# A change to a kernel

A Trainium2 kernel in Tile. Each change is traced through the code before it is run; then its result is given, and at the end why.

## The inputs

From the reference program:

~~~python
D_MODEL = 1024
BATCH = 1
SEQ = 1024
DEPTH = 1
CONV_CH = D_MODEL
CONV_WIDTH = 31
N_HEADS = 16
HEAD_DIM = 64
ATTN_DIM = N_HEADS * HEAD_DIM
DILATION_GROUPS = ((128, 1), (512, 4), (2048, 16))
ATTN_BLOCK = 128
D_FF = 2816
FFN_CONV_WIDTH = 3
EPS = 1e-6
SPLITS = (2 * CONV_CH, 2 * CONV_CH + ATTN_DIM, 2 * CONV_CH + 2 * ATTN_DIM, 2 * CONV_CH + 3 * ATTN_DIM)
IN_COLS = 2 * CONV_CH + 3 * ATTN_DIM + 2 * D_MODEL
kernel_name = "hybrid_conformer_conv_dilated_attn_block"
_drawn_inputs = setup_inputs
def setup_inputs(seed: int = 0) -> dict:
    key = jax.random.key(seed)
    ks = jax.random.split(key, 18)
    f32 = jnp.float32
    def nrm(k, shape, scale):
        return jax.random.normal(k, shape, f32) * scale
    return {
        'x': nrm(ks[0], (BATCH, SEQ, D_MODEL), 1.0),
        'norm1_g': 1.0 + nrm(ks[1], (DEPTH, D_MODEL), 0.1),
        'w_in': nrm(ks[2], (DEPTH, D_MODEL, IN_COLS), D_MODEL ** -0.5),
        'gate_b': nrm(ks[3], (DEPTH, 2 * D_MODEL), 0.02),
        'conv_w': nrm(ks[4], (DEPTH, CONV_WIDTH, CONV_CH), CONV_WIDTH ** -0.5),
        'conv_b': nrm(ks[5], (DEPTH, CONV_CH), 0.02),
        'conv_norm_g': 1.0 + nrm(ks[6], (DEPTH, CONV_CH), 0.1),
        'w_conv_out': nrm(ks[7], (DEPTH, CONV_CH, D_MODEL), CONV_CH ** -0.5),
        'q_norm_g': 1.0 + nrm(ks[8], (DEPTH, HEAD_DIM), 0.1),
        'k_norm_g': 1.0 + nrm(ks[9], (DEPTH, HEAD_DIM), 0.1),
        'w_attn_out': nrm(ks[10], (DEPTH, ATTN_DIM, D_MODEL), ATTN_DIM ** -0.5),
        'w_out': nrm(ks[11], (DEPTH, D_MODEL, D_MODEL), D_MODEL ** -0.5),
        'norm2_g': 1.0 + nrm(ks[12], (DEPTH, D_MODEL), 0.1),
        'w_up': nrm(ks[13], (DEPTH, D_MODEL, 2 * D_FF), D_MODEL ** -0.5),
        'ffn_conv_w': nrm(ks[14], (DEPTH, FFN_CONV_WIDTH, 2 * D_FF), FFN_CONV_WIDTH ** -0.5),
        'ffn_conv_b': nrm(ks[15], (DEPTH, 2 * D_FF), 0.02),
        'w_down': nrm(ks[16], (DEPTH, D_FF, D_MODEL), D_FF ** -0.5),
    }
def setup_inputs(seed=0):
    import zlib
    import numpy as np
    out = dict(_drawn_inputs(seed))
    spreads = {}
    factors = {'gate_b': 8.0, 'conv_b': 4.126, 'q_norm_g': 4.121, 'k_norm_g': 3.58, 'ffn_conv_b': 4.043}
    for name, (base, spread) in spreads.items():
        noise = np.random.default_rng([zlib.crc32(name.encode()), seed]).standard_normal(out[name].shape)
        drawn = base * np.exp(spread * noise) if base else spread * noise
        out[name] = __import__('jax').numpy.asarray(drawn.astype(out[name].dtype))
    for name, factor in factors.items():
        out[name] = (out[name] * factor).astype(out[name].dtype)
    return out
~~~

## The kernel

This version passes the check below. Parts that the changes do not touch are left out, as marked.

~~~python
# ... lines 1 to 4 stand in the diff
import concourse.bass as bass
import concourse.bacc as bacc
import concourse.tile as tile
from concourse import mybir
from concourse.bass_utils import run_bass_kernel_spmd
from concourse.masks import make_identity
from concourse._compat import with_exitstack
F32 = mybir.dt.float32
F32R = mybir.dt.float32r
AF = mybir.ActivationFunctionType
ALU = mybir.AluOpType
# ... lines 16 to 18 left out
P = 128
D = 1024
T = 1024
KT = D // P
H = 16
DH = 64
DFF = 2816
FT = DFF // P
CW = 31
# ... lines 28 to 30 left out
WARM = 7
FRONT = (0, 1, 0, 0, 0, 0, 1, 1)
BEHIND = (0, 1, 0, 2, 2, 0, 1, 1)
BACK = 12
READ = 5
DEEP = 2
NEAR_END = 4
VALUES = 6
COPIES = (-1, 0, 1)
APART = (2, 3, 4, 5, 6)
# ... lines 41 to 47 stand in the diff
C_CW = 0
C_CB = C_CW + KT * CW
C_CG = C_CB + KT
C_GB = C_CG + KT
C_FW = C_GB + 2 * KT
C_FB = C_FW + 2 * FT * FW
C_QG = C_FB + 2 * FT
C_KG = C_QG + 1
C_N = C_KG + 1
@with_exitstack
def block_kernel(ctx: ExitStack, tc: tile.TileContext, x, xT, x0, g2, pack, mask,
                 w_first, w_ch, w_qkv, w_co, w_ao, w_o, w_up, w_down, out):
    nc = tc.nc
    act, dve, pool, pe, sp = nc.scalar, nc.vector, nc.gpsimd, nc.tensor, nc.sync
    cst = ctx.enter_context(tc.tile_pool(name="cst", bufs=1))
    wp = ctx.enter_context(tc.tile_pool(name="wp", bufs=1))
    psB = ctx.enter_context(tc.tile_pool(name="psB", bufs=4, space=PSUM))
    pairs_cm = tc.tile_pool(name="psA", bufs=2, space=PSUM)
    psA = [pairs_cm.__enter__()]
    dr = ctx.enter_context(tc.tile_pool(name="dr", bufs=1, space=DRAM))
    def big_ps(name):
        return psA[0].tile([P, T], F32, tag="A", name=name)
    def bank_ps(name):
        return psB.tile([P, 512], F32, tag="B", name=name)
    pk = cst.tile([P, C_N], F32, name="pk")
# ... lines 73 to 77 left out
    def split(hi, lo, src):
        act.activation(hi, src, AF.Copy)
        dve.tensor_tensor(out=lo, in0=src, in1=hi.bitcast(F32), op=ALU.subtract)
    def stage(src, name):
        raw = wp.tile([P, 1024], F32, tag="raw", bufs=4, name=f"raw_{name}")
        sp.dma_start(raw.rearrange("p (a b) -> p a b", a=src.shape[1]) if len(src.shape) == 3 else raw, src)
# ... lines 84 to 89 left out
    def wpiece(src, name, raw=None):
        raw = stage(src, name) if raw is None else raw
# ... lines 92 to 99 left out
    def gemm_half(o, w, actT, half):
        hi, lo = w
        ah, al = actT[0][half], actT[1][half]
        for k in range(KT):
# ... lines 104 to 106 left out
            yield
# ... lines 108 to 128 left out
    def spill(dst, src):
        sp.dma_start(dst.bitcast(F32), src.bitcast(F32))
    def fetch(dst, src):
        sp.dma_start(dst.bitcast(F32), src.bitcast(F32))
    dq, dk = ([dr.tile([P, 2, 4, T], F32R, name=f"{n}{i}") for i in range(2)] for n in ("dq", "dk"))
    dv = [dr.tile([T, 8, P], F32R, name=f"dv{i}") for i in range(2)]
    db12 = [dr.tile([P, 4, 512], F32R, name=f"db12_{i}") for i in range(2)]
    dgate = [dr.tile([P, T], F32, name=f"dgate{i}") for i in range(16)]
    da = dr.tile([P, KT, T], F32, name="da")
    dya = [dr.tile([P, T], F32, name=f"dya{i}") for i in range(8)]
    do_ = dr.tile([KT, 2, P, T], F32, name="do")
    dff = [dr.tile([P, T], F32, name=f"dff{i}") for i in range(FT)]
# ... lines 141 to 145 left out
    count = [0, 0, 0]
    marks = [0, 0]
    def ask_piece(hi, lo, src):
        pieces.append((hi, lo, src, count[2]))
        count[0] += 1
    half_done, highs = [], []
    def piece_low():
        while half_done:
            hi, lo, src = half_done.pop(0)
            dve.tensor_tensor(out=lo, in0=src, in1=hi.bitcast(F32), op=ALU.subtract)
            count[1] += 1
    def piece_high(age=0):
        if pieces and count[2] - pieces[0][3] >= age:
            hi, lo, src, _ = pieces.popleft()
            highs.append(act.activation(hi, src, AF.Copy))
            half_done.append((hi, lo, src))
# ... lines 162 to 165 left out
    def side_steps(hT, da, firsts, seconds):
# ... lines 167 to 175 left out
        def ask_conv(half, k):
# ... lines 177 to 179 left out
            marks[half] = count[0]
        def gate(c, half):
            def go(w):
# ... lines 183 to 189 left out
                steps = gemm_half(gp, w, hT, half)
                for _ in range(KT - 1):
                    yield next(steps)
                next(steps)
                sg = cst.tile([P, 512], F32, tag="f2", bufs=2, name=f"gs_{c}_{half}")
                act.activation(sg, gp, AF.Copy)
                sp.dma_start(dgate[c][:, half * 512 : half * 512 + 512], sg)
                yield
            uses.append((w_ch[16 + c], f"gt{c}", go))
        def conv_out(c, half):
            def go(w):
# ... lines 201 to 203 left out
                steps = gemm_half(yp, w, aT, half)
                for _ in range(KT - 1):
                    yield next(steps)
                next(steps)
                ya = cst.tile([P, 512], F32, tag="f2", bufs=2, name=f"ya_{c}_{half}")
                act.activation(ya, yp, AF.Copy)
                sp.dma_start(dya[c][:, half * 512 : half * 512 + 512], ya)
                yield
            uses.append((w_co[c], f"co{c}", go))
# ... lines 213 to 224 left out
        src = {n: w for w, n, _ in uses}
        last = {n: i for i, (_, n, _) in enumerate(uses)}
        got = {}
        for i, (_, n, go) in enumerate(uses):
            while len(got) < min(len(keys), keys.index(n) + 3):
# ... lines 230 to 233 left out
                got[keys[k]] = w, count[0]
# ... lines 235 to 237 left out
            while count[1] < need:
                one_piece()
            yield from go(w)
    def load_split(dst, src, half, name, ks=range(0, KT, 2)):
# ... lines 242 to 247 left out
    hb1_cm = tc.tile_pool(name="hb1", bufs=1, side="right", reuse_waits="tile")
# ... lines 249 to 253 left out
    pT_cm = tc.tile_pool(name="phT", bufs=1, side="right", reuse_waits="tile")
    pT = pT_cm.__enter__()
    p1_cm = tc.tile_pool(name="ph1", bufs=1)
    p1 = p1_cm.__enter__()
    if True:
# ... lines 259 to 265 left out
        xt_ = [[rooms4[i - 2] if i > 1 and not half else
                p1.tile([P, CW - 1 + T], F32, tag="apad", bufs=9, name=f"xT{half}_{i}") for i in range(4)]
               for half in range(2)]
        xts = [[t[:, 0 if i or half else KT :][:, 0:T].rearrange("p (a b) -> p a b", a=2) for i, t in enumerate(ts)]
# ... lines 270 to 273 left out
        raw0 = [wp.tile([P, 1024], F32, tag="raw", bufs=4, name=f"raw_gv{n}") for n in range(4)]
        def first_weights(k):
            for i, c in enumerate(sides(k)):
                sp.dma_start(of_piece(raw0, k)[:, c],
                             w_first[k].rearrange("p c -> (p c)").rearrange("(i p c) -> i p c", i=len(sides(k)), p=P)[i])
        for k in range(KT):
            if k:
                sp.dma_start(xk(0, k), xT[0, k])
            else:
                sp.dma_start(xt_[0][0][:, 0 : KT + 512], x0)
            first_weights(k)
        xn = [None] * 8
        def natural(tt):
            xn[tt] = rooms[tt - 2] if tt > 1 else p1.tile([P, CW - 1 + T], F32, tag="apad", bufs=9, name=f"xn_{tt}")[:, 0:T]
            return sp.dma_start(xn[tt], x[tt * P : (tt + 1) * P, :])
        for tt in range(4, 8):
            natural(tt)
        for i in range(4):
            sp.dma_start(xts[1][i], xT[1, 2 * i : 2 * i + 2].rearrange("k p t -> p k t"))
        for tt in range(2):
# ... lines 294 to 299 left out
        st1 = p1.tile([P, 2, 8], F32, name="st1")
        fr = p1.tile([P, 8], F32R, name="fr")
        ones_r = p1.tile([P, P], F32R, name="ones_r")
        def squares(tt):
            act.activation(xn[tt], xn[tt], AF.Square, accum_out=st1[:, 0, tt : tt + 1])
# ... lines 305 to 313 left out
        def diagonals(half):
            c = slice(4 * half, 4 * half + 4)
            dgs[half] = [p1.tile([P, 527], F32R, tag="csum", bufs=1, name=f"dg_{half}")[:, 0:512],
                         p1.tile([P, T], F32R, tag="sqacc", bufs=1, name=f"dgl_{half}")[:, 0:512]]
# ... lines 318 to 325 left out
        def high(half, k, scale=None):
            kw = {} if scale is None else {"scale": scale}
            act.activation(hT[0][half][:, k, :], xk(half, k), AF.Copy, **kw)
# ... lines 329 to 343 left out
        def first_split(k):
            raw, hi, lo = (of_piece(t, k) for t in (raw0, *wfirst))
            for c in sides(k):
                act.activation(hi[:, c], raw[:, c], AF.Copy)
# ... lines 348 to 356 left out
        apad = []
        turns = lambda t: t.rearrange("p (m s) -> p s m", s=2)
        apad_room = []
        def padded(c):
            a = p1.tile([P, CW - 1 + T], F32, tag="apad", bufs=9, name=f"apad_{c}")
            apad_room.append(a)
            apad.append(a.rearrange("p (s m) -> p s m", s=2))
            pool.memset(apad[c][:, :, 0:15], 0.0)
        def gated(c, half, raw):
            if half == 0:
                padded(c)
            a = apad[c][:, :, 15 + half * 256 : 15 + half * 256 + 256]
# ... lines 369 to 378 left out
        def banks(c, half, big):
# ... lines 380 to 382 left out
            else:
                glu0[c, half] = [bank_ps(f"glu{n}_{c}_{half}") for n in "gv"]
# ... lines 385 to 387 left out
        with tc.manual_schedule(engines={ENG.Activation, ENG.DVE, ENG.PE}):
# ... lines 389 to 391 left out
            act.activation(bias2, ones[:, 0:KT], AF.Copy)
            act.activation(ones_r, ones, AF.Copy)
# ... lines 394 to 399 left out
            for tt in range(4, 8):
                squares(tt)
# ... lines 402 to 412 left out
            with tc.issue_after(last_x.ins):
                sp.dma_start(pk, pack)
# ... lines 415 to 417 left out
            for k in range(KT):
                high(1, k)
                if 1 < k < 6:
                    squares(k - 2)
# ... lines 422 to 432 left out
            rows[0] = p1.tile([P, T], F32, tag="sqacc", bufs=1, name="rb")[:, 0:512]
            act.activation(rows[0], spread0, AF.Copy)
            pair(1, 1, b, HH + HL + LH, 0)
            glu0[1, 1].append(bank_ps("gluv_1_1"))
# ... lines 437 to 441 left out
            for k in range(KT):
# ... lines 443 to 448 left out
                elif k == 2:
                    w2.append(wpiece(w_ch[2], "v2", raw2[1]))
                elif k == 4:
                    gated(1, 1, False)
        behind_norm = ctx.enter_context(ExitStack())
        behind_norm.enter_context(tc.issue_after(settled1.ins))
        dve.tensor_tensor(out=qkg, in0=pk[:, C_QG : C_QG + 1], in1=pk[:, C_KG : C_KG + 1], op=ALU.mult)
        dve.tensor_scalar(qkg, qkg, DH ** -0.5, None, op0=ALU.mult)
        behind_norm.close()
        for i in range(2):
            spill(db12[i], hT[i][1][:, 0:4, :])
        sqacc = p1.tile([P, T], F32, tag="sqacc", bufs=1, name="sqacc")
        taps = pk[:, C_CW : C_CW + KT * CW].rearrange("p (c j) -> p c j", c=KT)
        both = p1.tile([P, KT, 16], F32, name="both")
# ... lines 463 to 491 stand in the diff
                dve.tensor_tensor(out=acc[:, 512:], in0=s_, in1=acc[:, 0:512], op=ALU.subtract)
                yield
# ... lines 494 to 559 stand in the diff
            for _ in range(n):
                pulled[0] += next(steps, 7) != 7
            if n==400: print("PULLED", pulled, file=sys.stderr)
            if n==400: pulled[0]=-9999
        def conv_factors():
            pss = conv_banks[2]
            for tt in range(8):
                pe.matmul(pss[:, tt : tt + 1], sqacc[:, tt * P : (tt + 1) * P], ones[:, 0:1], start=True, stop=True)
            rs8 = p1.tile([P, 8], F32, name="crs8")
            cs8 = p1.tile([P, 8], F32, name="css8")
            rstd_of(rs8, pss[:, 0:8], D, cs8)
            return rs8
        def conv_diagonal(rs8):
            room = pq[:, 0:T]
# ... lines 574 to 576 left out
            conv_acc.append(room)
        def conv_spread():
            dgs = conv_acc[8].rearrange("p (a b) -> p a b", a=8)
            for tt in range(8):
# ... lines 581 to 583 left out
                if tt % 4 == 3:
                    dve.tensor_copy(sqacc[:, (tt // 4) * 512 : (tt // 4) * 512 + 512], psr)
        def conv_result(c):
            ct = conv_acc[c]
            dve.tensor_tensor(out=ct, in0=ct, in1=sqacc, op=ALU.mult)
            ordered = conv_acc[c - 1]
            act.activation(turns(ordered), ct.rearrange("p (s m) -> p s m", s=2), AF.Silu,
                           scale=pk[:, C_CG + c : C_CG + c + 1])
# ... lines 592 to 595 left out
        sub, add = ALU.subtract, ALU.add
# ... lines 597 to 616 left out
            s = raws[n][2] = wp.tile([P, 1024], F32, tag="raw", bufs=4, name=f"gs_{n}")
# ... lines 618 to 629 left out
        def begun(n):
            c11[n] = cst.tile([P, 512], F32, tag="f2", bufs=2, name=f"c11_{n}")
            act.activation(c11[n], xz[n][:, 0:512], AF.Copy)
            tt_(c11[n], xz[n][:, 512:1024], c11[n], add)
            if n < len(GLU):
                act.activation(c11[n], c11[n], AF.Sigmoid)
            else:
                sp.dma_start(dgate[PAIRS[n][0] - 16][:, 0:512], c11[n])
        half_of = lambda c, half: apad[c][:, :, 15 + half * 256 : 15 + half * 256 + 256]
# ... lines 639 to 641 left out
        with tc.issue_after(settled1.ins), tc.manual_schedule(engines=hand):
            padded(2)
            gv = [big_ps(f"glu{n}_2") for n in "gv"]
# ... lines 645 to 667 left out
            pq = p1.tile([P, CW - 1 + T], F32, tag="apad", bufs=9, name="pq")
# ... lines 669 to 674 left out
            for n, (a, b) in enumerate(PAIRS):
                X = xz[n][:, 0:512]
                Y = spare_bank
                (sh, sl), (gh, gl) = pw[n]["s12"], pw[n]["s3"]
                inner = 0 < n < N - 1
                glu = n < len(GLU)
                if n + 2 < N:
                    load(n + 2, 0)
                if n + 1 < N:
                    load(n + 1, 1)
                parts(n, "s4", "s4")
                if n == 0:
                    begun(1)
                    for i in range(2):
                        tt_(xts[1][2 + i], xts[0][2 + i], xts[1][2 + i], sub)
                if inner:
# ... lines 691 to 706 stand in the diff
                    sp.dma_start(dgate[b - 16][:, 512:1024], p5)
                if n + 1 < N:
                    sums(n + 1)
# ... lines 710 to 725 stand in the diff
                else:
                    c21 = cst.tile([P, 512], F32, tag="f2", bufs=2, name=f"c21_{n}")
                    act.activation(c21, X, AF.Copy)
                    sp.dma_start(dgate[b - 16][:, 0:512], c21)
                if inner:
# ... lines 731 to 737 stand in the diff
                    def last_v1(c=b):
                        act.activation(c12, c12, AF.Sigmoid)
                        dve.tensor_tensor(out=half_of(c, 1), in0=turns(p5), in1=turns(c12), op=ALU.mult)
                else:
                    sp.dma_start(dgate[a - 16][:, 512:1024], c12)
        for i in range(2):
            fetch(b12[i], db12[i])
        pT_cm.__exit__(None, None, None)
        def qkv_head(ch, tt, ps):
            kind, g8 = ch % 3, ch // 3
            psv = ps.rearrange("p (h d) -> p h d", h=8)
            if kind == 2:
                vt = p1a.tile([P, 1024], F32R, tag="t4", bufs=4, name=f"v_{ch}_{tt}").rearrange("p (h s d) -> p h s d", h=8, s=2)
                split(vt[:, :, 0, :], vt[:, :, 1, :], psv)
                spill(dv[g8][tt * P : (tt + 1) * P], vt.rearrange("p h s d -> p h (s d)"))
                return None
            sq = p1a.tile([P, 512], F32, tag="sq", bufs=2, name=f"sq_{ch}_{tt}")
            ss = p1a.tile([P, 8], F32, tag="ss8", bufs=2, name=f"ss8_{ch}_{tt}")
            rs = p1a.tile([P, 8], F32, tag="rs8", bufs=2, name=f"rs8_{ch}_{tt}")
            act.activation(sq, ps, AF.Square)
            dve.tensor_reduce(out=ss, in_=sq.rearrange("p (h d) -> p h d", h=8), axis=AX.X, op=ALU.add)
            rstd_of(rs, ss, DH, ss)
            qn = p1a.tile([P, 512], F32, tag="qn", bufs=3, name=f"qn_{ch}_{tt}")
            for h in range(8):
                act.activation(qn[:, h * DH : h * DH + DH], psv[:, h, :], AF.Copy, scale=rs[:, h : h + 1])
            return ch, tt, qn
        def qkv_tail(ch, tt, qn):
            kind, g8 = ch % 3, ch // 3
            pt = turn_banks[tt % 2]
            for j in range(4):
                pe.transpose(pt[:, j * P : (j + 1) * P], qn[:, j * P : (j + 1) * P], ident)
            qh = p1a.tile([P, 512], F32R, tag="qh", bufs=2, name=f"qh_{ch}_{tt}")
            ql = p1a.tile([P, 512], F32R, tag="ql", bufs=2, name=f"ql_{ch}_{tt}")
            if kind == 0:
                act.activation(qh, pt, AF.Copy, scale=qkg)
                dve.scalar_tensor_tensor(out=ql, in0=pt, scalar=qkg, in1=qh.bitcast(F32),
                                         op0=ALU.mult, op1=ALU.subtract)
            else:
                split(qh, ql, pt)
            dst = dq if kind == 0 else dk
            for s, t in ((0, qh), (1, ql)):
                spill(dst[g8][:, s, :, tt * P : (tt + 1) * P], t.rearrange("p (a b) -> p a b", a=4))
# ... lines 780 to 787 stand in the diff
        slots = [[wp.tile([P, 1024], F32R, tag=f"w{a}", bufs=4, name=f"qkv_{a}{i}") for a in ("hi", "lo")]
                 for i in range(4)]
        slots.append([p1a.tile([P, 1024], F32R, name=f"qkv_{a}4") for a in ("hi", "lo")])
        def qkv_piece(ch, j):
            piece = slots[(4 * ch + j) % 5]
            split(*piece, wqkv[ch][j])
            return [t.rearrange("p (a b) -> p a b", a=2) for t in piece]
        last = 48
        banks_, sums_, norms_ = {}, {}, {}
        wnow = []
        def head_sums(n):
            ch, tt = divmod(n, 8)
            ps = banks_[n]
            if ch % 3 == 2:
                psv = ps.rearrange("p (h d) -> p h d", h=8)
                vt = p1a.tile([P, 1024], F32R, tag="t4", bufs=4, name=f"v_{ch}_{tt}").rearrange("p (h s d) -> p h s d", h=8, s=2)
                split(vt[:, :, 0, :], vt[:, :, 1, :], psv)
                spill(dv[ch // 3][tt * P : (tt + 1) * P], vt.rearrange("p h s d -> p h (s d)"))
                return
            sq = p1a.tile([P, 512], F32, tag="sq", bufs=2, name=f"sq_{ch}_{tt}")
            ss = p1a.tile([P, 8], F32, tag="ss8", bufs=2, name=f"ss8_{ch}_{tt}")
            rs = p1a.tile([P, 8], F32, tag="rs8", bufs=2, name=f"rs8_{ch}_{tt}")
            act.activation(sq, ps, AF.Square)
            dve.tensor_reduce(out=ss, in_=sq.rearrange("p (h d) -> p h d", h=8), axis=AX.X, op=ALU.add)
            rstd_of(rs, ss, DH, ss)
            sums_[n] = rs
        def head_norm(n):
            if n not in sums_:
                return
            psv = banks_[n].rearrange("p (h d) -> p h d", h=8)
            qn = norms_[n] = p1a.tile([P, 512], F32, tag="qn", bufs=3, name=f"qn_{n}")
            for h in range(8):
                act.activation(qn[:, h * DH : h * DH + DH], psv[:, h, :], AF.Copy, scale=sums_[n][:, h : h + 1])
        def head_turn(n):
            if n not in norms_:
# ... lines 823 to 828 stand in the diff
                ch, tt = divmod(n, 8)
                kind, g8 = ch % 3, ch // 3
                if tt == 0 and n:
                    wnow = wnext
# ... lines 833 to 842 stand in the diff
                    rs8 = conv_factors()
                if n == TAIL_AT + 3:
                    conv_diagonal(rs8)
                if n == TAIL_AT + 4:
                    conv_spread()
                head_sums(n)
                for c in range(*RESULTS.get(n, (0, 0))):
                    conv_result(c)
                head_turn(n - 2)
# ... lines 852 to 874 stand in the diff
    p2b_cm = tc.tile_pool(name="ph2b", bufs=1, side="right", reuse_waits="tile")
    p2b = p2b_cm.__enter__()
    if True:
        gates = side_steps(hT, da, (), LATE)
        vals = {}
        laid = {}
        def ready2(tag, shape, dt, bufs, name):
            return laid.pop(tag) if tag in laid else p2b.tile(shape, dt, tag=tag, bufs=bufs, name=name)
        def values(h):
            v = p2b.tile([P, 8, P], F32R, tag="v", bufs=2, name=f"v_{h}")
            fetch(v, dv[h // 8].rearrange("(t p) h d -> p h t d", p=P)[:, h % 8])
            vf = p2b.tile([P, 4, P], F32R, tag="vf", bufs=2, name=f"vf_{h}")
            fetch(vf, dv[h // 8][0:512].rearrange("(j r) h d -> j h r d", r=4)[:, h % 8])
# ... lines 888 to 893 left out
        def by_residue(h, n):
            t = tiles[h][0][:, 512:] if n == 0 else tiles[h][n][:, 0:512]
# ... lines 896 to 900 left out
        def least(pt, s, m, nm):
            dve.tensor_tensor_reduce(out=pt, in0=s, in1=m, scale=-1.0, scalar=3e38,
                                     op0=ALU.add, op1=ALU.min, accum_out=nm)
        def score_bank(at, name):
            return (psH.tile([P, 512], F32, tag="S", name=name) if at % 2 else
                    psH.tile([P, T], F32, tag="A", name=name)[:, 0:512])
        def score(h, tiles, units):
            q, kh, kl, m = tiles
            made = []
            if units == ("far",):
                return score_far(h, m)
            s = score_bank(at_[0], f"s_{h}_{units[0]}")
            tag, size = "p" + "".join(map(str, units)), sum((i + 1 - lowest(i)) * P for i in units)
            whole = ready2(tag, [P, size], F32, 2, f"{tag}_{h}")
            at = 0
            for i in units:
# ... lines 917 to 921 left out
                pts[h, i] = whole[:, c], st
                made.append((s[:, c], m[:, 512 - c.stop + c.start : 512], *pts[h, i]))
            for sc, mc, pt, st in made:
                least(pt, sc, mc, st[:, 0:1])
            return [u[2:] for u in made]
        def score_far(h, m):
            s = psH.tile([P, T], F32, tag="A", name=f"s_{h}_far").rearrange("p (r a j) -> p r a j", r=4, a=2)
            whole = ready2("pf", [P, 512], F32, 2, f"pf_{h}").rearrange("p (r j) -> p r j", r=4)
# ... lines 930 to 932 left out
            dve.tensor_tensor(out=whole, in0=s[:, :, 1], in1=m[:, 512:640].unsqueeze(1).to_broadcast([P, 4, P]), op=ALU.add)
            for r in range(4):
                pts[h, "far", r] = whole[:, r], own[h][:, 1, r]
                least(whole[:, r], s[:, r, 0], whole[:, r], own[h][:, 1, r, 0:1])
            return [pts[h, "far", r] for r in range(4)]
        def powers(pt, st):
            act.activation(pt, pt, AF.Exp, bias=st[:, 0:1], scale=-1.0, accum_out=st[:, 1:2])
# ... lines 940 to 948 left out
        def near_to_far(h):
            for i in range(4):
                queued[:] = [sp.dma_start(other[h][32 * i : 32 * i + 32, 1], own[h][:, 0, i])]
        def far_out(h):
            sp.dma_start(dstat[h % 2], own[h][:, 1])
        def far_to_near(h):
            with tc.issue_after(queued[0].ins):
                sp.dma_start(other[h][:, 0], dstat[h % 2].rearrange("(i a) r s -> (a r) i s", i=4))
        def compare(h):
            f = ready2("both", [P, 2, 4], F32, 2, f"both_{h}")
# ... lines 959 to 972 left out
        def flip(h, half, group):
# ... lines 974 to 979 left out
            if group == ("far",):
                for r in range(4):
                    turn(r, pts[h, "far", r][0])
                    uses.append((("far", r), slice(r * P, (r + 1) * P)))
                c = slice(0, 512)
            else:
                used = []
                for kt in group:
# ... lines 988 to 993 left out
                    uses.append(((kt, slice((q0 - 4 * half) * P, (q1 - 4 * half) * P)), cols))
                    used.append(cols)
# ... lines 996 to 998 left out
            act.activation(runs(ph[:, c]), order(pp[:, c]), AF.Copy)
# ... lines 1000 to 1017 left out
        def result(h, half):
# ... lines 1019 to 1021 left out
            read_out[h, half] = act.activation(tmp.rearrange("p (i a r) -> p i a r", i=4, r=4),
                                               o.rearrange("p (i r a) -> p i a r", i=4, r=4), AF.Copy)
            sp.dma_start(do_[h // 2].rearrange("i (d r) t -> (i d) r t", r=2)[:, h % 2, cs], tmp)
        def fill(n):
            for _ in range(n):
                next(gates, None)
        hb2, o_sums, o_highs, settled_o = [], [], [], []
        def o_fetch(half, k):
            cs = slice(half * 512, half * 512 + 512)
            part = lambda i: do_[k : k + 2, i, :, cs].rearrange("k p t -> p k t")
            raw = stage(part(0), f"o_{half}{k}").rearrange("p (a b) -> p a b", a=2)
            hi, lo = (oT[i][half][:, k : k + 2, :] for i in range(2))
            fetch(lo, part(1))
            return raw, hi, lo
        def o_step(new):
            if o_highs:
                raw, hi, lo = o_highs.pop()
                settled_o.append(dve.tensor_tensor(out=lo, in0=raw, in1=hi.bitcast(F32), op=ALU.subtract))
            if o_sums:
                raw, hi, lo = o_sums.pop()
                act.activation(hi, raw, AF.Copy)
                o_highs.append((raw, hi, lo))
            if new:
                raw, hi, lo = new.pop(0)
                dve.tensor_tensor(out=raw, in0=raw, in1=lo.bitcast(F32), op=ALU.add)
                o_sums.append((raw, hi, lo))
        SCORES = (((3,), (2,), (1,), (0,)), (("far",), (7,), (6,), (4, 5)))
        slots = [(h, half, n) for h in range(H) for half in range(2) for n in range(4)]
        pts = {}
        late, done = [], None
        for tag, n, dt, bufs in (("pf", 512, F32, 2), ("p7", 512, F32, 2), ("p6", 384, F32, 2), ("p45", 512, F32, 2),
                                 ("p3", 512, F32, 2), ("p2", 384, F32, 2), ("p1", 256, F32, 2), ("p0", 128, F32, 2),
# ... lines 1054 to 1056 left out
        with tc.manual_schedule(engines={ENG.Activation, ENG.DVE, ENG.PE, ENG.Pool}):
# ... lines 1058 to 1060 left out
            for at in range(len(slots) + BACK + 1):
                count[2] += 1
                cur = slots[at] if at < len(slots) else None
                front, behind = (FRONT[at % 8], BEHIND[at % 8] + (START[at] if at < BACK else 0)) if cur else TAIL
                new = []
                if cur is not None:
# ... lines 1067 to 1090 left out
                while len(pend) > (DEEP if at < len(slots) + NEAR_END else 1):
                    for w in pend.pop(0):
                        done = weigh(*w) or done
                late = []
                if done is not None:
                    result(*done)
                    done = None
# ... lines 1098 to 1107 left out
                if at == len(slots):
                    p2_cm.__exit__(None, None, None)
                    hb2.append(ctx.enter_context(tc.tile_pool(name="hb2a", bufs=1, reuse_waits="tile")))
# ... lines 1111 to 1128 left out
    psA[0] = ctx.enter_context(tc.tile_pool(name="psA2", bufs=2, space=PSUM, reuse_waits="tile"))
    hb2.append(ctx.enter_context(tc.tile_pool(name="hb2b", bufs=1, reuse_waits="tile")))
    def hb2_tile(shape, dt, tag, name):
        return hb2[int(tag[3])].tile(shape, dt, tag=tag, name=name)
    p3_cm = tc.tile_pool(name="ph3", bufs=1, reuse_waits="tile")
    p3 = p3_cm.__enter__()
    if True:
# ... lines 1136 to 1145 left out
        sp.dma_start(gb2, bass.AP(tensor=g2.tensor, offset=g2.offset, ap=[[0, P], [1, D]]))
# ... lines 1147 to 1257 left out
        for tt in range(8):
# ... lines 1259 to 1267 left out
        for tt in range(4):
# ... lines 1269 to 1287 left out
            s = wp.tile([P, 1024], F32, tag="raw", bufs=4, name=f"s12_{f}")
# ... lines 1289 to 1310 left out
        sub, add = ALU.subtract, ALU.add
# ... lines 1312 to 1316 left out
        with tc.manual_schedule(engines={ENG.Activation, ENG.DVE, ENG.PE}):
# ... lines 1318 to 1343 left out
            t1 = [view(wp.tile([P, 1024], F32, tag="raw", bufs=4, name=f"cb_t1_{i}")) for i in range(2)]
            xc = wp.tile([P, 1024], F32, tag="raw", bufs=4, name="xc")
            hb1_cm.__exit__(None, None, None)
            p4r_cm = tc.tile_pool(name="ph4r", bufs=1, side="right", reuse_waits="tile")
# ... lines 1348 to 1369 left out
            p4_cm = tc.tile_pool(name="ph4", bufs=1, reuse_waits="tile")
# ... lines 1371 to 1394 left out
            X, Z = xz0[:, 0:512], xz0[:, 512:1024]
# ... lines 1396 to 1418 left out
    if True:
        def up_end(f, u):
            for part in range(2):
                src, acc = u[:, part], u[:, 2 + part]
# ... lines 1423 to 1432 left out
        def up_rest(f, xz, sw, gw, s4):
# ... lines 1434 to 1436 left out
            X, Z = xz if f == 2 else (xz[:, 0:512], xz[:, 512:1024])
# ... lines 1438 to 1451 left out
            whole = product(X, gh[:, 4:8], gl[:, 4:8], *blk["t4"], False)
# ... lines 1453 to 1458 left out
            raw = pl.tile([P, G * 512], F32, tag="raw" if pl is wp else "wr", bufs=4,
                          name=f"wr{k}{j}_{fs[0]}")[:, : len(fs) * 512]
# ... lines 1461 to 1464 left out
        for f in range(FT):
# ... lines 1466 to 1477 left out
            with tc.issue_after(settled.ins), tc.issue_after(formed.ins):
                if f:
                    copied, whole, last_u = up_rest(f, *r)
# ... lines 1481 to 1489 left out
    with tc.tile_pool(name="ph5", bufs=1, reuse_waits="tile") as p5_:
        keep3 = {}
        xs_ = [big_ps(f"dx_{n}") for n in range(2)]
        X = [t[:, h * 512 : h * 512 + 512] for t in xs_ for h in range(2)]
# ... lines 1494 to 1514 left out
        sub, add = ALU.subtract, ALU.add
        tt = lambda o, a, b, op: dve.tensor_tensor(out=o, in0=a, in1=b, op=op)
# ... lines 1517 to 1554 left out
        def part(n, fs):
# ... lines 1556 to 1585 left out
        def finish(name, banks, half, j, n):
            k = keep3[name][n]
            whole = tt(k, banks[n], k, add)
# ... lines 1589 to 1591 left out
        for fs in groups:
# ... lines 1593 to 1598 left out
            p2 = (gsplit(b21, f"b21_{fs[0]}"), wsplit(a12, f"a12_{fs[0]}"))
# ... lines 1600 to 1684 left out
~~~

## The check

Each version is built for the chip and then run in the instruction-level simulator with its race detector on. The run must end, and the outputs must be finite and agree with the reference within bounds. A version can fail by a data race, a semaphore race, a deadlock, NaN or inf, wrong values, a read of memory that it has not written, or a refusal by the build. The simulator fills memory that was never written with NaN and refuses most reads of bytes that still belong to an earlier tile. Tile gives a tile its slot at its first write; tiles of one tag take their slots in the order in which the code first writes them, while other ready work may be reordered; a deadlock over slots is found when the kernel is built. The race detector takes semaphore waits and drains, with what follows from them, as order. Queue order serves between TensorE's matmuls and transposes, except in the row-tile case below; on another engine it does not order a compute instruction's write after an earlier compute instruction's read, whatever the distance. It also counts as data races, when nothing orders them, two engines on one PSUM bank and 32-partition quadrant, reads included; two matmuls from different row tiles of one tiling mode into one bank and quadrant; and two Pool instructions in which different Q7 cores both read or both write the same 16 partitions, the cores being counted from each operand's start partition. A wait on an engine's compute instruction covers its earlier compute instructions. Most reads of SBUF or PSUM bytes last written under another tensor's name are refused, padding included.

## Change 1, to the kernel above

~~~diff
--- before.py
+++ after.py
@@ -1,4 +1,3 @@
-import itertools
 from collections import deque
 from contextlib import ExitStack
 import numpy as np
@@ -41,7 +40,11 @@
 START = (1, 1, 1, 1, 0, 0, 0, 0, 0, 0, 0, 0)
 TAIL = (1, 1)
 LATE = (12, 13, 14, 15)
-CONV_Q, CONV_V, CONV_7, CONV_0, TAIL_AT = 4, 6, 0, 2, 36
+PULLS = (2, 2, 2, 2)
+ODD_PAIR = 2
+ODDS = (3, 2, 3, 2, 3, 2, 2, 1)
+CONVS = ((3, 5, 5, 5, 5, 4, 5, 1), (2, 7, 7, 7, 7, 6, 7, 4))
+TAIL_AT, HEAD_AT = 36, 44
 RESULTS = {41: (0, 2), 42: (2, 4), 43: (4, 6), 44: (6, 8)}
 GLU = (3, 4, 5, 6, 7)
 PAIRS = tuple((8 + c, c) for c in GLU) + tuple((16 + i, 17 + i) for i in range(0, 12, 2))
@@ -463,29 +466,34 @@
         conv_acc = []
         conv_banks = [bank_ps(f"conv{i}") for i in range(3)]
         spare_bank = bank_ps("spare")
+        odd_sums = {}
+        def odd_steps():
+            for c in range(8):
+                zo = apad[c][:, 1]
+                o = odd_sums[c] = p1.tile([P, 513], F32, tag="codd", bufs=2, name=f"codd_{c}")
+                act.activation(o, zo[:, 0:513], AF.Copy, scale=taps[:, c, 1:2])
+                for i in range(1, 15):
+                    part = p1.tile([P, 513], F32, tag="cpart", bufs=3, name=f"cpart_{c}_{i}")
+                    act.activation(part, zo[:, i : i + 513], AF.Copy, scale=taps[:, c, 2 * i + 1 : 2 * i + 2])
+                    pool.tensor_tensor(out=o, in0=o, in1=part, op=ALU.add)
+                    yield c, i
         def conv_steps():
             dve.tensor_copy(both[:, :, 0:1], taps[:, :, 0:1])
             dve.tensor_tensor(out=both[:, :, 1:16], in0=taps[:, :, 2:31:2], in1=taps[:, :, 1:30:2], op=ALU.add)
             dve.tensor_scalar(bias2, pk[:, C_CB : C_CB + KT], 2.0, None, op0=ALU.mult)
             made = {}
             def begin(c):
-                ze, zo = apad[c][:, 0], apad[c][:, 1]
                 e = conv_banks[2 * c % 3]
-                o = p1.tile([P, 513], F32, tag="codd", bufs=2, name=f"codd_{c}")
-                act.activation(o, zo[:, 0:513], AF.Copy, scale=taps[:, c, 1:2])
-                act.activation(e, ze[:, 0:512], AF.Identity, bias=pk[:, C_CB + c : C_CB + c + 1],
+                act.activation(e, apad[c][:, 0, 0:512], AF.Identity, bias=pk[:, C_CB + c : C_CB + c + 1],
                                scale=taps[:, c, 0:1])
-                made[c] = [e, o, None]
-            def tap(c, out_, src, i, w):
+                made[c] = [e]
+            def tap(out_, src, i, w):
                 dve.scalar_tensor_tensor(out=out_, in0=src[:, i : i + 512], scalar=w, in1=out_, op0=ALU.mult, op1=ALU.add)
-            def odd(c, i):
-                o, zo = made[c][1], apad[c][:, 1]
-                part = p1.tile([P, 513], F32, tag="cpart", bufs=3, name=f"cpart_{c}_{i}")
-                act.activation(part, zo[:, i : i + 513], AF.Copy, scale=taps[:, c, 2 * i + 1 : 2 * i + 2])
-                pool.tensor_tensor(out=o, in0=o, in1=part, op=ALU.add)
             def join(c):
-                e, o, _, s_ = made[c]
-                acc = apad_room[c][:, 0:T]
+                (e, s_), acc = made[c], apad_room[c][:, 0:T]
+                while odd_at[0] < (c, 14):
+                    odd(1)
+                o = odd_sums[c]
                 dve.tensor_tensor(out=acc[:, 0:512], in0=e, in1=o[:, 0:512], op=ALU.add)
                 yield
                 pool.tensor_tensor(out=o[:, 0:512], in0=o[:, 0:512], in1=o[:, 1:513], op=ALU.subtract)
@@ -494,66 +502,52 @@
                 pool.tensor_tensor(out=acc[:, 512:], in0=acc[:, 512:], in1=o[:, 0:512], op=ALU.add)
                 conv_acc.append(acc)
             def squares(c):
-                acc, o = conv_acc[c], made[c][1]
+                acc, o = conv_acc[c], odd_sums[c]
                 if c == 0:
                     act.activation(sqacc, acc, AF.Square)
                 else:
                     act.activation(o[:, 0:512], acc[:, 0:512], AF.Square)
                     part = p1.tile([P, 513], F32, tag="cpart", bufs=3, name=f"csq_{c}")[:, 0:512]
                     act.activation(part, acc[:, 512:], AF.Square)
-                    made[c].append(part)
-            def add_squares(c):
-                if c:
-                    pool.tensor_tensor(out=sqacc[:, 0:512], in0=sqacc[:, 0:512], in1=made[c][1][:, 0:512], op=ALU.add)
-                    pool.tensor_tensor(out=sqacc[:, 512:], in0=sqacc[:, 512:], in1=made[c][-1], op=ALU.add)
+                    pool.tensor_tensor(out=sqacc[:, 0:512], in0=sqacc[:, 0:512], in1=o[:, 0:512], op=ALU.add)
+                    pool.tensor_tensor(out=sqacc[:, 512:], in0=sqacc[:, 512:], in1=part, op=ALU.add)
             begin(0)
-            for c in range(9):
-                if c == 8:
-                    yield from join(7)
-                    squares(7)
-                    add_squares(7)
-                    return
-                e, o, _ = made[c]
-                ze = apad[c][:, 0]
+            for c in range(8):
+                e, ze = made[c][0], apad[c][:, 0]
                 z = p1.tile([P, 527], F32, tag="csum", bufs=1, name=f"csum_{c}")
                 pool.tensor_tensor(out=z, in0=ze, in1=apad[c][:, 1], op=ALU.add)
-                done = itertools.count()
-                odds = iter(range(1, 15))
-                def step():
-                    if next(done) % 2 == 0:
-                        for n in itertools.islice(odds, 1):
-                            odd(c, n)
-                even = lambda i: tap(c, e, ze, i, taps[:, c, 2 * i : 2 * i + 1])
-                for i in range(1, 4):
+                even = lambda i: tap(e, ze, i, taps[:, c, 2 * i : 2 * i + 1])
+                whole = lambda i: tap(s_, z, i, both[:, c, i : i + 1])
+                for i in range(1, 5):
                     even(i)
-                    step()
                     yield
                 if c:
                     yield from join(c - 1)
+                for i in range(5, 9):
+                    even(i)
+                    yield
                 s_ = conv_banks[(2 * c + 1) % 3]
                 made[c].append(s_)
                 act.activation(s_, z[:, 0:512], AF.Identity, bias=bias2[:, c : c + 1], scale=both[:, c, 0:1])
-                for i in range(4, 16):
+                for i in range(9, 16):
                     even(i)
-                    step()
                     yield
-                    if i > 4:
-                        tap(c, s_, z, i - 4, both[:, c, i - 4 : i - 3])
-                        step()
+                    if i > 9:
+                        whole(i - 9)
                         yield
-                    if i == 7 and c:
+                    if i == 11 and c:
                         squares(c - 1)
-                    if i == 9 and c:
-                        add_squares(c - 1)
-                        del made[c - 1]
-                for i in range(12, 16):
-                    tap(c, s_, z, i, both[:, c, i : i + 1])
-                    step()
-                    if i == 12 and c < 7:
+                for i in range(7, 16):
+                    whole(i)
+                    if i == 11 and c < 7:
                         begin(c + 1)
                     yield
-                assert next(odds, None) is None
-        steps = conv_steps()
+            yield from join(7)
+            squares(7)
+        steps, odds, odd_at = conv_steps(), odd_steps(), [(-1, 0)]
+        def odd(n):
+            for _ in range(n):
+                odd_at[0] = next(odds, (9, 0))
         pulled = [0]
         def conv(n):
             import sys
@@ -691,16 +685,16 @@
                     parts(n + 1, 0, "v")
                 if 0 < n <= len(GLU):
                     last_v1()
-                conv(n > len(GLU))
                 product(X, sh[:, 4:8], sl[:, 4:8], *form["t2"], False)
                 act.activation(c12, X, AF.Copy)
                 if n == 0:
                     for i in range(2):
                         token_form("t4", i)
-                conv(3 if n else 0)
+                conv(PULLS[0] if n else 0)
                 product(Y, sh[:, 0:4], sl[:, 0:4], *form["t1"], True)
                 act.activation(p5, Y, AF.Copy)
-                conv(3 if n else 0)
+                odd(1)
+                conv(PULLS[1] if n else 0)
                 product(X, gh[:, 0:4], gl[:, 0:4], *b12, False)
                 tt_(p5, X, p5, add)
                 if not glu:
@@ -710,16 +704,16 @@
                 if inner:
                     pair_first(n + 1)
                     parts(n + 1, 2, "s12")
-                    conv(3)
+                    conv(PULLS[2])
                     begun(n + 1)
-                    conv(2)
+                    odd(1)
+                    conv(PULLS[3])
                 else:
                     product(Y, *pw[n]["s4"], *b22, False)
                     tt_(c12, Y, c12, add)
                     if n + 1 < N:
                         parts(n + 1, 2, "s12")
                 paired = product(X, gh[:, 4:8], gl[:, 4:8], *form["t4"], False)
-                conv(not glu)
                 if glu:
                     padded(b)
                     dve.tensor_tensor(out=half_of(b, 0), in0=turns(X), in1=turns(c11[n]), op=ALU.mult)
@@ -731,7 +725,7 @@
                     product(Y, *pw[n]["s4"], *b22, False)
                 if n + 1 < N:
                     parts(n + 1, 1, "s3")
-                conv(1)
+                odd(ODD_PAIR)
                 if inner:
                     tt_(c12, Y, c12, add)
                 if glu:
@@ -780,8 +774,8 @@
         pairs_cm.__exit__(None, None, None)
         psQ_cm = tc.tile_pool(name="psQ", bufs=1, space=PSUM, reuse_waits="tile")
         psQ = psQ_cm.__enter__()
-        turn_banks = [psQ.tile([P, 512], F32, tag="T", bufs=1, name="qt"), spare_bank]
-        psQ.tile([P, 512], F32, tag="Q", bufs=3, name="qkv")
+        turn_banks = [psQ.tile([P, 512], F32, name="qt"), spare_bank]
+        qkv_banks = [psQ.tile([P, 512], F32, name=f"qkv{i}") for i in range(3)]
         p1a_cm = tc.tile_pool(name="ph1a", bufs=1, side="right", reuse_waits="tile")
         p1a = p1a_cm.__enter__()
         wqkv = [[stage(w_qkv[0, :, 2 * j : 2 * j + 2, :], f"qkv0_{j}") for j in range(4)]]
@@ -823,6 +817,17 @@
                 return
             (ch, tt), qn = divmod(n, 8), norms_[n]
             qkv_tail(ch, tt, qn)
+        queued = []
+        def head(h):
+            hp, r, g8 = h // 2, (h % 2) * DH, h // 8
+            q = p2.tile([P, T], F32R, tag="q", bufs=2, name=f"q_{h}")
+            kk = p2.tile([P, 2, T], F32R, tag="kk", bufs=2, name=f"kk_{h}")
+            m = p2.tile([P, 640], F32, tag="m", bufs=2, name=f"m_{h}")
+            fetch(q, dq[g8].rearrange("p s c t -> (p s) c t")[2 * r : 2 * r + P, hp % 4, :])
+            for s in range(2):
+                fetch(kk[s:P:2], dk[g8][r : r + DH, :, hp % 4, :])
+            queued[:] = [sp.dma_start(m, mask[h])]
+            return q, kk[:, 0], kk[:, 1], m
         with tc.manual_schedule(engines=hand):
             wnow = [qkv_piece(0, j) for j in range(4)]
             for n in range(last):
@@ -833,10 +838,11 @@
                 if tt == 2 and ch < 5:
                     k2, g2_ = (ch + 1) % 3, (ch + 1) // 3
                     wqkv.append([stage(w_qkv[k2 * 2 + g2_, :, 2 * j : 2 * j + 2, :], f"qkv{ch + 1}_{j}") for j in range(4)])
-                banks_[n] = psQ.tile([P, 512], F32, tag="Q", bufs=3, name=f"qkv_{ch}_{tt}")
+                banks_[n] = qkv_banks[(n + 1) % 3]
                 last_v = gemm_tok(banks_[n], hT, wnow, tt)
-                import sys; (n == TAIL_AT and print('BEFORE TAIL', pulled, file=sys.stderr))
-                conv(400 if n == TAIL_AT else CONV_7 if tt == 7 else CONV_0 if tt == 0 else CONV_V if kind == 2 else CONV_Q)
+                import sys; (n <= TAIL_AT and print('TAIL', n, pulled, odd_at, file=sys.stderr))
+                odd(ODDS[tt])
+                conv(400 if n == TAIL_AT else CONVS[kind == 2][tt])
                 if tt == 7 and ch < 5:
                     wnext += [qkv_piece(ch + 1, j) for j in range(1, 4)]
                 if n == TAIL_AT + 2:
@@ -852,23 +858,13 @@
                 head_norm(n - 1)
                 if tt == 5 and ch < 5:
                     wnext = [qkv_piece(ch + 1, 0)]
-        queued = []
-        def head(h):
-            hp, r, g8 = h // 2, (h % 2) * DH, h // 8
-            q = p2.tile([P, T], F32R, tag="q", bufs=2, name=f"q_{h}")
-            kk = p2.tile([P, 2, T], F32R, tag="kk", bufs=2, name=f"kk_{h}")
-            m = p2.tile([P, 640], F32, tag="m", bufs=2, name=f"m_{h}")
-            fetch(q, dq[g8].rearrange("p s c t -> (p s) c t")[2 * r : 2 * r + P, hp % 4, :])
-            for s in range(2):
-                fetch(kk[s:P:2], dk[g8][r : r + DH, :, hp % 4, :])
-            queued[:] = [sp.dma_start(m, mask[h])]
-            return q, kk[:, 0], kk[:, 1], m
+                if n == HEAD_AT:
+                    p1_cm.__exit__(None, None, None)
+                    p2_cm = tc.tile_pool(name="ph2", bufs=1, reuse_waits="tile")
+                    p2 = p2_cm.__enter__()
+                    tiles = {0: head(0)}
         act.activation(warm, mhalf[:, 0:7], AF.Exp)
         p1a_cm.__exit__(None, None, None)
-        p1_cm.__exit__(None, None, None)
-        p2_cm = tc.tile_pool(name="ph2", bufs=1, reuse_waits="tile")
-        p2 = p2_cm.__enter__()
-        tiles = {0: head(0)}
     psQ_cm.__exit__(None, None, None)
     psH_cm = tc.tile_pool(name="psH", bufs=1, space=PSUM, reuse_waits="tile")
     psH = psH_cm.__enter__()
~~~

### Trace

1. The diff, in order.
   - Import: `itertools` is dropped.
   - Constants: `PULLS`, `ODD_PAIR`, `ODDS`, `CONVS` and `HEAD_AT` are added.
   - Convolution: the odd taps move to a second generator, `odd_steps`, which uses tags `codd` (bufs=2) and `cpart` (bufs=3). `join` forces odd steps, `squares` absorbs `add_squares`, and the even and whole taps are re-paced over `conv_banks`.
   - Pair loop: new `conv` and `odd` counts.
   - `psQ`: four fixed tiles replace the tags `T` and `Q`.
   - qkv loop: `banks_[n] = qkv_banks[(n + 1) % 3]`, and `odd(ODDS[tt])` comes before `conv(...)`.
   - `head` moves up; `p1` closes and `p2` opens at n = 44.

2. Is a name left dangling? `itertools` was used in the removed `step` and `done`; no other printed line uses it. `odd` and `odd_at` are bound before the first pull runs `join`, and `odd_sums` is filled by `odd_steps`. `made[c]` holds `[e, s_]` when `join` unpacks it. No printed line fails on a name.

3. Pulls per channel. Channel 0 yields 4 (even 1–4), 4 (even 5–8), 7 (even 9–15), 6 (whole 1–6) and 9 (whole 7–15), which is 30. Channels 1–7 add the two yields of `join`, giving 32. With the last join the total is 30 + 7·32 + 2 = 256. As a test of whether pulls hide in unprinted lines, the old calls give 1 + 48 + 13 + 56 + 9 = 127 in the pair loop and 26 + 26 + 38 + 26 + 14 = 130 before n = 36. That is 257 against the same 256 steps, so the printed calls account for the work.

4. New counts in the pair loop, N = 5 + 6 = 11. At n = 0 there are no pulls and odd(1) + odd(2) = 3. At n = 1..9 there are 2+2+2+2 = 8 pulls and 1+1+2 = 4 odd steps. At n = 10 there are 4 pulls and 3 odd steps. In total that is 76 pulls and 42 odd steps, exactly channels 0, 1 and 2 at 14 each.

5. Can `odd_steps` read an `apad` that is not yet filled? Channel 1 starts at odd step 15, in n = 3, and channel 2 at step 29, in n = 7. Both rooms are gated before or early in the loop. `padded(b)` for channel 3 runs at n = 0 and its second half is written by `last_v1` at n = 1, while odd channel 3 starts only after the pair loop. The last GLU room, channel 7, is filled by n = 5. The read order closes.

6. Is `o` complete before `join`? `while odd_at[0] < (c, 14): odd(1)` forces it. At join(0), pull 35, the odd count is at least 19; at join(1), pull 67 (n = 9), it is at least 35, against the 28 needed. No forcing occurs, and the join data are complete.

7. `codd` has two slots. Tile c+2 takes the slot of tile c, so its first write, `act.activation(o, zo[:, 0:513], ...)`, waits for every accessor of `codd_c`. Those accessors include `squares(c)`, which for c > 0 writes `o[:, 0:512]` on ACT and reads it on Pool. Is `squares(c)` always written before `codd_{c+2}` starts?
   - For c = 0, `squares(0)` does not touch `o`. The last user is join(0), near pulls 35–37, in n = 5, and `codd_2` starts at odd step 29 in n = 7. That closes.
   - For c = 1, `squares(1)` runs in channel 2 on the resume after whole(2) of i = 11. Channel 2's yields are 4, 2, 4, then 1 (i = 9), 2 (i = 10) and 2 (i = 11), making 15, so the squares come on its 16th pull. That is pull 30 + 32 + 16 = 78.

8. At the end of the pair loop the pull count is 76, so `squares(1)` is not yet written. The qkv loop at n = 0 does `odd(ODDS[tt])` first, with ODDS[0] = 3. Odd step 43 is the first of channel 3: it makes `codd_3` and issues its ACT write. Only then does `conv(CONVS[False][0])`, three pulls, reach pull 78. On ACT the write of `codd_3` therefore stands before `act.activation(o[:, 0:512], acc[:, 0:512], AF.Square)`, which is an accessor of `codd_1`.

9. Does this pattern repeat, or is it one marginal pull? `squares(2)` is at pull 110. `codd_4` starts at odd step 57: the counts after n = 0..5 are 45, 47, 50, 52, 55 and 57, so it starts at n = 5. Pulls before that point are 76 + 3 + 4·5 = 99. The write precedes `squares(2)` by 11 pulls. `codd_5`, step 71, comes at n = 12, with 76 + 33 + 3 + 15 = 127 pulls done against the 142 needed by `squares(3)`. The odd stream is well ahead of two slots.

10. Could the scheduler lift the squares over the waiting write? The loop stands under `tc.manual_schedule(engines=hand)`. The definition of `hand` is in left-out lines; the printed sibling blocks name Activation, DVE and PE. With ACT held in written order, `codd_3` waits for a release that needs a later ACT instruction. The Trainium skill states ScalarE's queue is strict FIFO, so the engine cannot step over the wait either. The cycle is one of slots, on ACT itself. If ACT were left free, the squares could go first.

11. Remaining places. `cpart`: each part is consumed by the Pool add written right after it, and `csq` likewise, so three slots turn over. `qkv_banks`: tile n reuses the bank of n − 3, whose `head_norm` was written at n − 2; that is ordinary tile dependence. Head at n = 44: `dq[0]` and `dk[0]` were spilled by about n = 18, `conv_result(6)` and `conv_result(7)` precede the exit, and the odd and conv generators are exhausted, so no later printed line touches `p1`. `p1` is on the left and `p1a` on the right, so closing `p1` first keeps each side's stack order.

12. Forecast: the head move and the fixed banks should hold. The odd generator's third-ahead `codd` allocation is written on ACT before the squares that free its slot, first at n = 0 of the qkv loop and by wider margins later. The build should report a deadlock over slots. The residue of doubt is the unseen `hand`.

Verdict before the run: it deadlocks (chance of passing: 10 in 100).

### Result

The version deadlocked.

~~~text
DeadlockException: Deadlock detected!
Tile csum_3_2639 (needed by I-2640, InstTensorTensor from kernel.py::518) is waiting for a slot of tag 'csum' of pool 'ph1' (bufs=1); all of that tag's slots are held by csum_2_2055.
Tile codd_3_2395 (needed by I-2396, InstActivation from kernel.py::474) is waiting for a slot of tag 'codd' of pool 'ph1' (bufs=2); all of that tag's slots are held by codd_1_1363, codd_2_1906.
Tile raw_qkv2_0_2988 (needed by I-2989, InstDMACopy from kernel.py::86) is waiting for a slot of tag 'raw' of pool 'wp' (bufs=4); all of that tag's slots are held by raw_qkv1_0_2472, raw_qkv1_1_2474, raw_qkv1_2_2476, raw_qkv1_3_2478.
If the tiles on a line above must be live at the same time, raise bufs= for their tag or give some of them another tag.
  line 1677, in kernel: with tile.TileContext(nc, schedule_with_timeline_sim=True) as tc:
~~~

## Trying a fix

Steps 8 to 10 found this: codd_3 (I-2396) is first written before `squares(1)` has freed codd_1, with codd_2 in the other of bufs=2. csum_3 and raw_qkv2_0 likely stall behind it. The repair starts an odd channel only after the squares two channels back.

~~~diff
--- before.py
+++ after.py
@@ -467,5 +467,5 @@
         conv_banks = [bank_ps(f"conv{i}") for i in range(3)]
         spare_bank = bank_ps("spare")
-        odd_sums = {}
+        odd_sums, squared = {}, [0]
         def odd_steps():
             for c in range(8):
@@ -504,4 +504,5 @@
             def squares(c):
                 acc, o = conv_acc[c], odd_sums[c]
+                squared[0] = c + 1
                 if c == 0:
                     act.activation(sqacc, acc, AF.Square)
@@ -548,4 +549,6 @@
         def odd(n):
             for _ in range(n):
+                if odd_at[0][1] == 14 and squared[0] < odd_at[0][0]:
+                    return
                 odd_at[0] = next(odds, (9, 0))
         pulled = [0]
~~~

Channel c+2 now starts only after squares(c) is written, so two codd slots serve and no bytes are added. The loop in join(c) cannot spin: squares(c-1) precedes it, which permits every channel up to c. Skipped odd steps are made up by later calls or, at the latest, there. What remains is a fault the first one hid, such as the early close of p1 or the space of p2. Chance of passing: 77 in 100.

The patched version passed the check.

The run confirms the patch, though not on a chip: it cures the slot cycle for the check, with the head move and the fixed banks in place. The guard gives up some of the odd stream's lead: a refused `odd` call is dropped, not deferred, and later calls or `join` make it up. For channel 2 it asks for `squares(0)`, which never touches `codd_0`; `join(0)` would be enough. With these counts that condition does not bind: `squares(0)` is on pull 46, in n = 6 of the pair loop, and channel 2 starts at odd step 29, in n = 7. No other place to mend shows.

## Why change 1 failed

The rule comes from the message and the check: a tag's next tile waits until a slot is released, so where an engine held in written order makes that tile's first write, the old tile's accessors on that engine, and any instruction there that its accessors on other engines wait for, must be written before the new tile's first write.

The original kernel has the same `bufs=2`, but there `begin(c + 1)` made the next tile late in channel c, at `i == 12`, after `squares(c - 1)` and `add_squares(c - 1)`.

On a chip. The build stops while the instructions are being ordered, so no program exists and nothing reaches a chip.

The trace in hindsight. The forecast was right. Steps 7 and 8 decided it, and both hold: `squares(1)` on pull 78 against 76 done, with odd step 43 written first.

Step 10 rested on the left-out definition of `hand`; the deadlock bears out its reading, since ACT did not lift `squares(1)` past the waiting write. The later repetitions of step 9 were not run, as the build stopped at `codd_3`. The patched version showed no second fault, which agrees with step 11.

To carry over. When a producer is split into its own generator with its own pace, count both streams and check, for each reuse of a tag's slot, that nothing the old tile's release needs, on the hand-ordered engine that first writes the new tile, is written after that first write.
